# A change to a kernel

A Trainium2 kernel in raw Bass. Each change is traced through the code before it is run; then its result is given, and at the end why.

## The inputs

From the reference program:

~~~python
D_MODEL = 1024
BATCH = 1
SEQ = 512
DEPTH = 2
N_MIXERS = 4
D_FF = 2816
NORM_EPS = 1e-6
N_SUBLAYERS = 3
N_ADA = 3 * N_SUBLAYERS
POOL_WINDOWS = (2, 4, 8, 16)
POOL_GROUP = D_MODEL // len(POOL_WINDOWS)
POOL_MAX_W = max(POOL_WINDOWS)
FOX_HEADS = 16
FOX_HEAD_DIM = D_MODEL // FOX_HEADS
FOX_BLOCK = 128
S5_GROUP = 16
S5_GROUPS = D_MODEL // S5_GROUP
S5_STATE = 64
S5_DT_MIN = 1e-3
S5_DT_MAX = 1e-1
CONV_WIDTH = 3
LAYERS_PER_MIXER = tuple(len(range(m, DEPTH, N_MIXERS)) for m in range(N_MIXERS))
N_BRANCH = 4
BRANCH_WIDTH = 256
MLA_HEADS = 4
MLA_Q_LORA = 384
MLA_KV_LORA = 128
MLA_NOPE = 64
MLA_ROPE = 32
MLA_V = 64
FNET_GROUPS = 4
FNET_GROUP_DIM = 64
DIFF_HEADS = 4
DIFF_HEAD_DIM = 32
HGRN_HEADS = 4
HGRN_KEY_DIM = 64
HGRN_VAL_DIM = 64
HGRN_CHUNK = 64
D_FF_2 = -(-8 * D_MODEL // (3 * 256)) * 256
ROPE_THETA = 10000.0
Q_BLOCK = 128
EPS = 1e-6
IN_TOTAL = sum(IN_WIDTHS)
_drawn_inputs = setup_inputs
def setup_inputs(seed=0):
    out = dict(first_inputs(seed))
    for name, value in second_inputs(seed + 1).items():
        if name != "x":
            out[name + "_2"] = value
    return out
def setup_inputs(seed=0):
    import zlib
    import numpy as np
    out = dict(_drawn_inputs(seed))
    spreads = {}
    factors = {'norm_g': 3.896,
     'pool_scale': 3.194,
     'fox_q_gain': 8.0,
     'fox_k_gain': 8.0,
     'ln_mix_2': 3.004,
     'mla_g_qa_2': 8.0,
     'mla_g_kva_2': 8.0,
     'mla_g_qn_2': 8.0,
     'mla_g_kn_2': 8.0,
     'diff_g_qn_2': 8.0,
     'diff_g_kn_2': 8.0,
     'diff_g_sub_2': 33.15,
     'hgrn_g_on_2': 30.564,
     'ln_ffn_2': 4.047,
     'diff_lk2_2': 3.165}
    for name, (base, spread) in spreads.items():
        noise = np.random.default_rng([zlib.crc32(name.encode()), seed]).standard_normal(out[name].shape)
        drawn = base * np.exp(spread * noise) if base else spread * noise
        out[name] = jnp.asarray(drawn.astype(out[name].dtype))
    for name, factor in factors.items():
        out[name] = (out[name] * factor).astype(out[name].dtype)
    return out
~~~

## The kernel

This version passes the check below. Parts that the changes do not touch are left out, as marked.

~~~python
from contextlib import ExitStack
import numpy as np
import concourse.bass as bass
from concourse import mybir
F32 = mybir.dt.float32
F32R = mybir.dt.float32r
BF16 = mybir.dt.bfloat16
U8 = mybir.dt.uint8
ALU = mybir.AluOpType
ACT = mybir.ActivationFunctionType
AX = mybir.AxisListType
P = 128
S = 512
# ... lines 14 to 21 left out
WORDS = 8 * P
# ... lines 23 to 39 left out
CONST = {"ident": 0, "ones": P, "blk64": 2 * P, "blk32": 3 * P, "rot32": 4 * P, "rot96": 5 * P, "mask": 6 * P,
         "dft": 7 * P}
NCONST = 9 * P
class Tally:
    def __init__(self):
# ... lines 45 to 49 left out
        self.z = 0
        self.square = 0
        self.item = 0
        self.block = 0
        self.head = 0
        self.opair = 0
        self.qk = 0
        self.turn = 0
# ... lines 58 to 63 stand in the diff
        self.table = ""
        self.level = 0
def build(nc, A, out):
    ctx = ExitStack()
    with ctx:
        def sem(name):
            return ctx.enter_context(nc.semaphore(name))
        base = (nc.sbuf_base + 31) // 32 * 32
# ... lines 72 to 81 left out
        CH = S * 4
# ... lines 83 to 106 left out
        sg = at("sg", [P, 2 * S], F32, "pairs")
        prod = at("prod", [P, 2 * S], F32, "pairs", 2 * CH)
# ... lines 109 to 119 left out
        ident, ones, blk64, blk32, rot32, rot96, mask = (
            consts[:, CONST[c]:CONST[c] + P] for c in ("ident", "ones", "blk64", "blk32", "rot32", "rot96", "mask"))
# ... lines 122 to 140 left out
        bank = [ctx.enter_context(nc.psum_tensor(f"bank{i}", [P, S], F32)) for i in range(8)]
# ... lines 142 to 190 left out
        grstd_ready = sem("grstd_ready")
        gnormed = sem("gnormed")
# ... lines 193 to 196 left out
        turned = sem("turned")
# ... lines 198 to 200 left out
        qk_ready = sem("qk_ready")
# ... lines 202 to 205 left out
        fox_pt_dve = sem("fox_pt_dve")
        gate_steps = sem("gate_steps")
        v_turned = sem("v_turned")
        v_ready = sem("v_ready")
        cum_ready = sem("cum_ready")
        part_done = sem("part_done")
        mix_loaded = [sem(f"mix_loaded{i}") for i in range(2)]
        rope_loaded = sem("rope_loaded")
# ... lines 214 to 219 stand in the diff
        rot_done = sem("rot_done")
        roped = sem("roped")
        split_hi = sem("split_hi")
        split_ready = sem("split_ready")
        hinit_ready = sem("hinit_ready")
        hkeys_ready = sem("hkeys_ready")
        hfac_ready = sem("hfac_ready")
        hscored = sem("hscored")
# ... lines 228 to 241 left out
        def chunk(t, i, n=1):
            if isinstance(i, int):
                return t[:, i * S:(i + n) * S]
            return t[:, bass.ds(i * S, n * S)]
# ... lines 246 to 260 left out
        def weights(u, step):
# ... lines 262 to 265 left out
            at_ = slice(side * WORDS, (side + 1) * WORDS)
            return w_hi[:, at_], w_lo[:, at_]
        def rbuf(i, rows):
            return chunk((sg, prod)[i % 4 // 2], i % 2)[0:rows]
        def wk(i, m=1):
            return work[:, i * S:(i + m) * S]
        def rk(i):
            return work_r[:, i * S:(i + 1) * S]
        POOL_H, POOL_T, POOL_BAND = 0, 8, 24
        POOL_Y = bank[4:8] + bank[4:8]
        def pool_band(k, part):
            at_, width = POOL_BAND * S + k // 2 * (2 * P + 16) + part * P, P if part < 2 else 2 ** (k // 2 + 1) - 1
            return work[:, at_:at_ + width]
# ... lines 279 to 309 left out
        def fox_high(kind, c):
            return rk((FOX_QH if kind == "q" else FOX_KH) + c % 2)
        def fox_low(kind, c):
            return rk(FOX_AT[kind] + c % 2)
        fox_cum_parts = rk(FOX_CUM + 1)
# ... lines 315 to 319 left out
        def branch_out(e, c):
            first = 4 * ((e + 1) % 2)
            return chunk(o_parts, first + c), chunk(o_parts, first + 2 + c)
# ... lines 323 to 331 left out
        MLA_UQ, MLA_UKV, MLA_Q, MLA_K, MLA_V, MLA_P = 14, 17, 5, 9, 18, 20
        DIFF_V, DIFF_ROPE, DIFF_O, DIFF_P = 6, 8, 10, 12
# ... lines 334 to 336 left out
        rope_m = (ex(4), ex(5))
        rope_d = (wk(DIFF_ROPE), wk(DIFF_ROPE + 1))
# ... lines 339 to 346 left out
        def mla_norms(l):
            qa, kva = VEC["mla_g_qa"] + 3 * l, VEC["mla_g_kva"] + l
            return [dict(srcs=[wk(0), wk(1), wk(2)], ones=ones, rows=P, scale=1.0 / 384,
                         outs=[(wk(c), wk(c), vec[:, qa + c:qa + c + 1]) for c in range(3)]),
                    dict(srcs=[wk(3)], ones=ones, rows=P, scale=1.0 / P, outs=[(wk(3), wk(3), vec[:, kva:kva + 1])])]
        def mla_head_norms(l):
            return [dict(srcs=[wk(c)], ones=ones, rows=96, scale=1.0 / 96,
                         outs=[(wk(c), wk(c), sgain[:, 1:2] if c < MLA_K else sgain[:, 4:5])])
                    for c in list(range(MLA_Q, MLA_Q + 4)) + list(range(MLA_K, MLA_K + 4))]
# ... lines 356 to 362 stand in the diff
                          v=[token_rows(MLA_V, t)[:, h * 64:(h + 1) * 64] for t in range(TB)]) for h in range(4)]
            return dict(heads=heads, p=lambda h, a: wk(MLA_P + 4 * (h % 2), 4), pt=lambda kc: ex(kc),
                        split=lambda c: branch_out(1, c), plain=None)
        def diff_norms(l):
            kn = vec[:, VEC["diff_kn"] + l:VEC["diff_kn"] + l + 1]
# ... lines 368 to 375 stand in the diff
            def parts_of(c, m):
                return diff_hi[c][rows(m)], rk(c)[rows(m)]
            heads = [dict(maps=[(parts_of(m // 4, m), parts_of(2 + m // 4, m)) for m in (2 * h, 2 * h + 1)],
                          v=[token_rows(DIFF_V, t)[:, h * 64:(h + 1) * 64] for t in range(TB)]) for h in range(4)]
            return dict(heads=heads, p=lambda h, a: wk(DIFF_P + 8 * (h % 2) + 4 * a, 4),
                        pt=lambda kc: ex(kc), split=None, plain=lambda c: wk(DIFF_O + c), neglam=neglam[:, 0:1])
        diff_sub_norms = [dict(srcs=[wk(DIFF_O + c)], ones=blk64, rows=P, scale=1.0 / 64,
                               outs=[(wk(DIFF_O + c), wk(DIFF_O + c), sgain[:, 3:4])]) for c in range(2)]
        def hgrn_norms(l):
            g = vec[:, VEC["hgrn_on"] + l:VEC["hgrn_on"] + l + 1]
            return [dict(srcs=[wk(H_OUT + c)], ones=blk64, rows=P, scale=1.0 / 64,
# ... lines 387 to 448 left out
        def _(sp):
# ... lines 450 to 520 left out
            def load_tables(l):
# ... lines 522 to 527 left out
                for i in range(2):
                    sp.dma_start(rope_m[i][0:96], A["rope_m"][i]).then_inc(mix_loaded[l], 16)
# ... lines 530 to 568 left out
        def _(pool):
            n = Tally()
            def add_squares():
                if n.norm == N_NORMS:
                    return
                for d in range(DC - 1):
                    e = (DC - 1) * n.norm + d
                    pool.wait_ge(sq_ready, n.xchunk + d + 1)
                    if d == 0:
                        if n.norm:
                            pool.wait_ge(stat_ready, n.norm)
                        nc.gpsimd.tensor_copy(ssum[:], chunk(sq, d % 2)).then_inc(ss_added, 1)
                    else:
                        pool.wait_ge(ss_added, e)
                        nc.gpsimd.tensor_tensor(ssum[:], ssum[:], chunk(sq, d % 2), ALU.add).then_inc(ss_added, 1)
# ... lines 584 to 596 left out
        def _(act):
# ... lines 598 to 611 left out
            def squares(d, i=0, per=0):
# ... lines 613 to 628 left out
                nc.scalar.activation(chunk(sq, d % 2), chunk(x, d + per * i), ACT.Square).then_inc(sq_ready, 1)
# ... lines 630 to 636 left out
            def shifted(high, k, shift):
                bias = shift[:, k:k + 1]
                if k == 0:
                    (first, rest), (t_first, t_rest) = halves(high, 0), halves(sg, 0)
# ... lines 641 to 646 left out
                nc.scalar.activation(high, chunk(sg, k % 2), ACT.Identity, bias=bias).then_inc(h_hi_ready, 1)
            def normed(shift):
                for k in range(DC):
                    shifted(chunk(h_hi, k), k, shift)
            def ffn(i):
                def step_in(j):
                    for c in range(4):
# ... lines 654 to 656 left out
                        if c % 2 == 0:
# ... lines 658 to 660 left out
                            nc.scalar.activation(chunk(sg, p % 2), GATE[p % 2][:], ACT.Silu).then_inc(silu_ready, 1)
                        else:
                            act.wait_ge(prod_ready, 2 * j + p + 1)
                            nc.scalar.activation(chunk(a_hi, 2 * j + c // 2), chunk(prod, p % 2), ACT.Copy) \
# ... lines 665 to 710 left out
            def roots(items):
                table("natural_log_exp_and_others")
                for g in range(0, len(items), 4):
                    group = items[g:g + 4]
                    for k, it in enumerate(group):
                        n.square += len(it["srcs"])
                        act.wait_ge(gsum_done, n.square)
                        if n.item + k >= 4:
                            act.wait_ge(gnormed, n.item + k - 3)
                        nc.scalar.activation(rbuf(n.item + k, it["rows"]), bank[4 + (n.item + k) % 2][0:it["rows"], :],
                                             ACT.Ln, scale=it["scale"], bias=eps[0:it["rows"], 0:1]) \
                            .then_inc(gln_ready, 1)
                    for k, it in enumerate(group):
                        r = rbuf(n.item + k, it["rows"])
                        act.wait_ge(gln_ready, n.item + k + 1)
                        nc.scalar.activation(r, r, ACT.Exp, scale=-0.5).then_inc(grstd_ready, 1)
                    n.item += len(group)
            def split_roped(r, first, last):
# ... lines 729 to 735 stand in the diff
                    for k in blocks:
                        e = h * mp * TB + k
                        a, b = k // TB, k % TB
                        col = (h % 2) * 8 + k
                        if h >= 2 and k == 0:
                            act.wait_ge(turned, n.turn + 4 * (h - 1))
                        act.wait_ge(nmax_ready, n.block + e + 1)
                        nc.scalar.activation(at_["p"](h, a)[:, b * S:(b + 1) * S], SCORES[(n.block + e) % 3][:], ACT.Exp,
                                             bias=nmax[:, col:col + 1],
                                             accum_out=rsum[:, col:col + 1]).then_inc(exp_ready, 1)
                def copies(h, kcs):
                    for kc in kcs:
                        t = n.turn + 4 * h + kc
                        act.wait_ge(turned, t + 1)
                        if h >= 1:
                            act.wait_ge(head_done, n.head + h)
                        nc.scalar.activation(at_["pt"](kc)[:], TURNS[t % 2][:], ACT.Copy).then_inc(pt_ready[t % 2], 1)
                def output_high(h):
                    act.wait_ge(head_done, n.head + h + 1)
                    if at_["split"]:
                        dst, src = at_["split"](h // 2)[0], bank[3][:]
                    else:
                        dst, src = at_["plain"](h // 2)[:, 0:S // 2], bank[3][:, 0:S // 2]
                    nc.scalar.activation(dst, src, ACT.Copy).then_inc(o_hi_ready, 1)
                first, middle, rest = scored_at(mp)
                exps(0, range(mp * TB))
                fill(fills)
# ... lines 763 to 768 stand in the diff
                    copies(h, (2, 3))
                    if not last:
                        exps(h + 1, rest)
                    if h % 2:
                        output_high(h)
                    if not last or tail:
                        fill(fills + h + 1)
# ... lines 776 to 788 left out
            def pool_mixer():
                act.dma_start(wk(POOL_BAND, 3)[:, 0:4 * (2 * P + 16)], A["pool_band"]).then_inc(band_loaded, 16)
                base = (n.norm - 1) * DC
                def turned(k):
                    act.wait_ge(h_turned, k + 1)
                    nc.scalar.activation(wk(POOL_T + k), bank[k % 2][:], ACT.Copy).then_inc(h_turned_copied, 1)
                def high(k):
                    act.wait_ge(pooled, k + 1)
                    nc.scalar.activation(chunk(h_hi, k), bank[2 + k % 2][:], ACT.Copy).then_inc(pooled_hi_ready, 1)
                for k in range(DC):
                    shifted(wk(POOL_H + k), k, shift_of(1))
                    if k >= 1:
                        turned(k - 1)
# ... lines 802 to 807 left out
                turned(DC - 1)
# ... lines 809 to 816 left out
            def fox():
# ... lines 818 to 830 left out
                def inverse_root(kind, c):
                    item = 2 * c + (kind == "k")
                    act.wait_ge(gsum_done, item + 1)
                    if item >= 4:
                        act.wait_ge(gnormed, item - 3)
                    r = rbuf(item, P)
                    nc.scalar.activation(r, fox_bank(kind, c)[:], ACT.Ln, scale=1.0 / 64, bias=eps[:, 0:1]) \
                        .then_inc(gln_ready, 1)
                    act.wait_ge(gln_ready, item + 1)
                    nc.scalar.activation(r, r, ACT.Exp, scale=-0.5).then_inc(grstd_ready, 1)
                def high(kind, c):
                    act.wait_ge(gnormed, 2 * c + (kind == "k") + 1)
# ... lines 843 to 866 left out
                def split_out(c):
                    act.wait_ge(head_done, 2 * c + 2)
                    nc.scalar.activation(chunk(o_hi, c), bank[7][:], ACT.Copy).then_inc(o_hi_ready, 1)
# ... lines 870 to 873 left out
                nc.scalar.activation(prod[0:16, 0:S], prod[0:16, 0:S], ACT.Exp).then_inc(gate_steps, 1)
                act.wait_ge(gate_steps, 2)
                nc.scalar.activation(prod[0:16, 0:S], prod[0:16, 0:S], ACT.Ln, bias=ones[0:16, 0:1]) \
# ... lines 877 to 909 left out
                n.item += 2 * DC
# ... lines 911 to 923 left out
            def splits(srcs, e):
# ... lines 925 to 969 left out
            def mix(l):
# ... lines 971 to 982 left out
                splits([wk(FNET_O + c) for c in range(2)], 0)
# ... lines 984 to 986 left out
                branch_high(MLA_FILL)
                roots(mla_norms(l))
                fill(MLA_FILL)
                parts([kr_turned[0:96]])
                parts([wk(MLA_Q + h)[0:96] for h in range(4)])
                parts([wk(MLA_K + h)[0:64] for h in range(4)])
                roots(mla_head_norms(l)[0:4])
                parts([token_rows(MLA_V, t) for t in range(TB)])
                roots(mla_head_norms(l)[4:8])
                act.wait_ge(kr_roped, l + 1)
                for h in range(4):
# ... lines 998 to 1009 stand in the diff
                for c in range(5):
                    project("diff", c, wk(c))
                roots(diff_norms(l)[0:2])
                project("diff", 5, wk(5))
                branch_high(DIFF_FILL)
# ... lines 1015 to 1024 stand in the diff
                act.wait_ge(gnormed, n.item)
                splits([wk(DIFF_O + c) for c in range(2)], 2)
                for c in H_ORDER[1:6]:
                    project("hgrn", c, wk(c), func=ACT.Sigmoid)
                n.table = ""
                for c in H_ORDER[6:]:
                    project("hgrn", c, wk(c))
# ... lines 1032 to 1039 left out
                splits([wk(H_OUT + c) for c in range(2)], 3)
                def merged_high(d):
                    act.wait_ge(merged_ready, (MERGES - DC) * (l + 1) - DC + d + 1)
                    nc.scalar.activation(chunk(m_hi, d), wk(MERGED + d), ACT.Copy, scale=0.5).then_inc(m_hi_ready, 1)
# ... lines 1044 to 1058 left out
            for d in range(DC):
# ... lines 1060 to 1064 left out
                else:
                    nc.scalar.activation(chunk(x, d), bank[d % 4][:], ACT.Copy).then_inc(x_written, 1)
# ... lines 1067 to 1089 left out
        def _(dve):
            n = Tally()
            chain = [0]
            def link(ins):
                chain[0] += 1
                ins.then_inc(dve_chain, 1)
                dve.wait_ge(dve_chain, chain[0])
# ... lines 1097 to 1105 left out
            def ada_add(m, v=0):
# ... lines 1107 to 1115 left out
                else:
                    dve.wait_ge(ada_added, v * ADA_PER_VEC + u - 1)
                    nc.vector.scalar_tensor_tensor(acc, w, cond[:, k:k + 1], acc, ALU.mult, ALU.add) \
                        .then_inc(ada_added, 1)
            def ada_finish(v=0):
# ... lines 1121 to 1125 left out
                nc.vector.tensor_tensor(dst, MODS[:, 0:DC], b, ALU.add).then_inc(mod_ready, 1)
            def norm(s):
                if s < 6:
# ... lines 1129 to 1131 left out
                    link(nc.vector.scalar_tensor_tensor(gain[:], mod[:, (v + 1) * DC:(v + 2) * DC], 1.0,
                                                        vec[:, g:g + DC], ALU.add, ALU.mult))
# ... lines 1134 to 1138 left out
                def low(k):
# ... lines 1140 to 1146 left out
                    if k == 0:
                        for half, (lo, t, hi) in enumerate(zip(halves(h_lo, 0), halves(sg, 0), halves(h_hi, 0))):
                            dve.wait_ge((h_hi_half, h_hi_ready)[half], (n.norm, e)[half] + 1)
                            ins = nc.vector.scalar_tensor_tensor(lo, t, shift[:, 0:1], hi.bitcast(F32), ALU.add,
# ... lines 1151 to 1154 left out
                    nc.vector.scalar_tensor_tensor(chunk(h_lo, k), chunk(sg, k % 2), shift[:, k:k + 1],
                                                   chunk(h_hi, k).bitcast(F32), ALU.add, ALU.subtract) \
                        .then_inc(h_ready, 1)
                for k in range(DC):
                    if k >= 2:
                        dve.wait_ge(h_hi_ready if s == 1 else h_ready, n.norm * DC + k - 1)
                    if k == 0:
                        for half, (t, xk, r) in enumerate(zip(halves(sg, 0), halves(x, 0), halves(rstd, 0))):
# ... lines 1163 to 1165 left out
                    else:
                        nc.vector.scalar_tensor_tensor(chunk(sg, k % 2), chunk(x, k), g[:, k:k + 1], rstd[:],
# ... lines 1168 to 1173 left out
            def pool_low(k):
                dve.wait_ge(pooled_hi_ready, k + 1)
                nc.vector.tensor_tensor(chunk(h_lo, k), bank[2 + k % 2][:], chunk(h_hi, k).bitcast(F32), ALU.subtract) \
                    .then_inc(h_ready, 1)
            def coefficients(s):
                if s < 6:
# ... lines 1180 to 1182 left out
                    link(nc.vector.tensor_scalar(coef[:], mod[:, v * DC:(v + 1) * DC], 1.0, half, ALU.add, ALU.mult))
                else:
                    link(nc.vector.memset(coef[:], 1.0))
            def residual(d, y, i=0, per=0):
                cd = coef[:, d + per * i:d + per * i + 1]
                if d + per * i == DC - 1:
                    for half, (xd, yd) in enumerate(zip(halves(x, DC - 1), (y[:, 0:S // 2], y[:, S // 2:S]))):
                        nc.vector.scalar_tensor_tensor(xd, yd, cd, xd, ALU.mult, ALU.add) \
                            .then_inc((x_half, x_written)[half], 1)
                    return
                nc.vector.scalar_tensor_tensor(chunk(x, d + per * i), y, cd, chunk(x, d + per * i),
                                               ALU.mult, ALU.add).then_inc(x_written, 1)
            def ffn(i, s):
                def step_in(j, ada):
# ... lines 1197 to 1200 left out
                    for c in range(4):
# ... lines 1202 to 1204 left out
                        if c % 2:
# ... lines 1206 to 1209 left out
                            nc.vector.tensor_tensor(chunk(prod, p % 2), chunk(sg, p % 2), UP[p % 2][:], ALU.mult) \
# ... lines 1211 to 1214 left out
                        if c % 2:
                            dve.wait_ge(a_hi_ready, 2 * j + p + 1)
                            nc.vector.tensor_tensor(chunk(a_lo, 2 * j + c // 2), chunk(prod, p % 2),
                                                    chunk(a_hi, 2 * j + c // 2).bitcast(F32),
# ... lines 1219 to 1246 left out
            def square(it, a):
# ... lines 1248 to 1251 left out
                nc.vector.tensor_tensor(chunk(sq, q % 2)[0:rows], it["srcs"][a][0:rows], it["srcs"][a][0:rows],
                                        ALU.mult).then_inc(gsq_ready, 1)
                n.square += 1
            def split_low(src, hi, lo):
                dve.wait_ge(qk_hi_ready, n.qk + 1)
                nc.vector.tensor_tensor(lo, src, hi.bitcast(F32), ALU.subtract).then_inc(qk_ready, 1)
                n.qk += 1
# ... lines 1259 to 1265 left out
            def fill(f):
# ... lines 1267 to 1269 left out
                nc.vector.scalar_tensor_tensor(wk(MERGED + f) if f < DC else gs[:], gs[:], 1.0, bank[7][:], ALU.add,
                                               ALU.mult).then_inc(gated_ready, 1)
                next_weights("gate", f)
                if f >= DC:
# ... lines 1274 to 1278 left out
                    nc.vector.tensor_tensor(m, m, gs[:], ALU.add).then_inc(merged_ready, 1)
# ... lines 1280 to 1284 left out
                        square(it, a)
            def normalise(items):
                for it in items:
                    r = rbuf(n.item, it["rows"])
                    dve.wait_ge(grstd_ready, n.item + 1)
                    for dst, src, gn in it["outs"]:
                        ins = nc.vector.scalar_tensor_tensor(dst[0:it["rows"]], src[0:it["rows"]],
# ... lines 1292 to 1298 stand in the diff
                    for k in range(mp * TB):
                        e = h * mp * TB + k
                        col = (h % 2) * 8 + k
                        dve.wait_ge(score_ready, n.block + e + 1)
                        nc.vector.tensor_reduce(nmax[:, col:col + 1], SCORES[(n.block + e) % 3][:], AX.X, ALU.max,
                                                negate=True).then_inc(nmax_ready, 1)
                def weights(h):
# ... lines 1306 to 1308 left out
                    if mp == 2:
                        link(nc.vector.tensor_scalar(rinv[:, col + 4:col + 8], rinv[:, col + 4:col + 8],
                                                     at_["neglam"], None, ALU.mult))
                    for b in range(TB):
                        p = at_["p"](h, 0)[:, b * S:(b + 1) * S]
# ... lines 1314 to 1316 left out
                        else:
                            p2 = at_["p"](h, 1)[:, b * S:(b + 1) * S]
                            link(nc.vector.tensor_scalar(p2, p2, rinv[:, col + 4 + b:col + 5 + b], None, ALU.mult))
                            nc.vector.scalar_tensor_tensor(p, p, rinv[:, col + b:col + b + 1], p2, ALU.mult, ALU.add) \
                                .then_inc(p_scaled, 1)
                def output_low(h):
                    dve.wait_ge(o_hi_ready, n.opair + h // 2 + 1)
                    if at_["split"]:
                        hi, lo_ = at_["split"](h // 2)
                        ins = nc.vector.tensor_tensor(lo_, bank[3][:], hi.bitcast(F32), ALU.subtract)
                    else:
                        ins = nc.vector.tensor_copy(at_["plain"](h // 2)[:, S // 2:S], bank[3][:, S // 2:S])
                    ins.then_inc(o_ready, 1)
# ... lines 1330 to 1338 stand in the diff
                if tail:
                    fill(fills + len(heads))
                n.block += TB * mp * len(heads)
                n.turn += TB * len(heads)
                n.head += len(heads)
                n.opair += len(heads) // 2
            def pool_mixer(s):
# ... lines 1346 to 1360 left out
                convert(4)
                product(3)
                convert(5)
                n.unit += 4
            def splits(srcs, e):
                for c, src in enumerate(srcs):
                    dve.wait_ge(split_hi, n.split + c + 1)
# ... lines 1368 to 1384 stand in the diff
                nc.vector.tensor_tensor(neglam[:, 1:2], vec[:, a + 2:a + 3], vec[:, a + 3:a + 4], ALU.mult) \
                    .then_inc(lam_steps, 1)
            def layer_scalars(l):
                init = 0.8 - 0.6 * float(np.exp(-0.3 * l))
                for col, name, f in ((1, "mla_qn", 96.0 ** -0.5), (2, "diff_qn", 32.0 ** -0.5),
                                     (3, "diff_sub", 1.0 - init)):
                    link(nc.vector.tensor_scalar(sgain[:, col:col + 1], vec[:, VEC[name] + l:VEC[name] + l + 1], f,
# ... lines 1392 to 1397 left out
                link(nc.vector.tensor_scalar(neglam[:, 0:1], neglam[:, 0:1], -init, None, ALU.add))
# ... lines 1399 to 1401 left out
                else:
                    link(nc.vector.tensor_tensor(lb[:, 0:4], lbw[:, 12:16], lbw[:, 4:8], ALU.mult))
                    link(nc.vector.tensor_scalar(lb[:, 4:8], lb[:, 0:4], -1.0, 1.0, ALU.mult, ALU.add))
            def gates(l):
                for c in range(4):
                    f = wk(H_F + c)
                    link(nc.vector.tensor_scalar(f, f, lb[:, 4 + c:5 + c], lb[:, c:c + 1], ALU.mult, ALU.add))
                link(nc.vector.tensor_scalar(wk(H_K, 4), wk(H_F, 4), -1.0, 1.0, ALU.mult, ALU.add))
# ... lines 1410 to 1454 left out
            def mix(l, s):
# ... lines 1456 to 1461 left out
                splits([wk(FNET_O + c) for c in range(2)], 0)
# ... lines 1463 to 1482 left out
                branch_low(MLA_FILL)
                normalise([latents, compressed])
                fill(MLA_FILL)
# ... lines 1486 to 1488 left out
                link(nc.vector.tensor_tensor(t, t, mla_ropes["sin"][64:96], ALU.mult))
                link(nc.vector.tensor_tensor(kr, kr, mla_ropes["cos"][64:96], ALU.mult))
                nc.vector.tensor_tensor(kr, kr, t, ALU.add).then_inc(kr_roped, 1)
# ... lines 1492 to 1495 left out
                dve.wait_ge(z_ready, n.z + 8)
                squares(heads[4:6])
                normalise(heads[0:4])
                squares(heads[6:8])
                n.z += 12
                dve.wait_ge(gnormed, n.item)
                ropes(mla_ropes, 0, 2)
# ... lines 1503 to 1514 stand in the diff
                dve.wait_ge(z_ready, n.z + 4)
                squares(norms[0:2])
                next_weights("diff", 4)
                squares(norms[2:4])
                next_weights("diff", 5)
                branch_low(DIFF_FILL)
                n.z += 6 + TB
# ... lines 1522 to 1532 stand in the diff
                next_weights("hgrn", H_ORDER[0])
                splits([wk(DIFF_O + c) for c in range(2)], 2)
                for c in H_ORDER[1:4]:
                    next_weights("hgrn", c)
                n.z += 4
                dve.wait_ge(z_ready, n.z)
                gates(l)
                next_weights("hgrn", H_ORDER[4])
                nc.vector.tensor_tensor(wk(H_SUM, 2), wk(H_K, 2), wk(H_K + 2, 2), ALU.add).then_inc(hinit_ready, 1)
# ... lines 1542 to 1559 left out
                dve.wait_ge(gnormed, n.item)
# ... lines 1561 to 1563 left out
                splits([wk(H_OUT + c) for c in range(2)], 3)
                def merged_low(d):
                    dve.wait_ge(m_hi_ready, DC * l + d + 1)
                    nc.vector.scalar_tensor_tensor(chunk(m_lo, d), wk(MERGED + d), 0.5, chunk(m_hi, d).bitcast(F32),
# ... lines 1568 to 1577 left out
            def fox(s):
                def low_weights(kind, c):
                    convert(fox_unit[kind, c] + 2)
                def squared(kind, c):
# ... lines 1582 to 1586 left out
                    nc.vector.tensor_tensor(chunk(sq, q % 2), src, src, ALU.mult).then_inc(gsq_ready, 1)
                def normed(kind, c):
                    item = 2 * c + (kind == "k")
                    dve.wait_ge(grstd_ready, item + 1)
                    gn = sgain[:, 0:1] if kind == "q" else vec[:, VEC["fox_k"]:VEC["fox_k"] + 1]
                    nc.vector.scalar_tensor_tensor(fox_raw(kind, c), fox_raw(kind, c), gn, rbuf(item, P), ALU.mult,
                                                   ALU.mult).then_inc(gnormed, 1)
                def low(src, hi, lo):
                    dve.wait_ge(qk_hi_ready, n.qk + 1)
                    nc.vector.tensor_tensor(lo, src, hi.bitcast(F32), ALU.subtract).then_inc(qk_ready, 1)
                    n.qk += 1
# ... lines 1598 to 1619 left out
                def split_out(c):
                    dve.wait_ge(o_hi_ready, c + 1)
                    nc.vector.tensor_tensor(chunk(o_lo, c), bank[7][:], chunk(o_hi, c).bitcast(F32),
# ... lines 1623 to 1628 left out
                link(nc.vector.tensor_scalar(f, f, vec[0:16, VEC["fox_b"]:VEC["fox_b"] + 1], None, ALU.add))
                link(nc.vector.tensor_scalar(prod[0:16, S:2 * S], f, -1.0, None, ALU.mult))
                nc.vector.tensor_tensor(prod[0:16, 0:S], f, prod[0:16, S:2 * S], ALU.min).then_inc(gate_steps, 1)
# ... lines 1632 to 1634 left out
                link(nc.vector.scalar_tensor_tensor(f, f, 0.0, prod[0:16, 0:S], ALU.min, ALU.subtract))
                link(nc.vector.memset(prod[0:16, S:2 * S], 1.0))
                link(nc.vector.memset(fox_cum_parts.bitcast(F32), 0.0))
                nc.vector.tensor_tensor_scan(cum, prod[0:16, S:2 * S], f, 0.0, ALU.mult, ALU.add).then_inc(cum_ready, 1)
# ... lines 1639 to 1674 left out
                n.item += 2 * DC
# ... lines 1676 to 1698 left out
            link(nc.vector.tensor_tensor(lbw[:, 0:4], lbw[:, 4:8], lbw[:, 8:12], ALU.add))
# ... lines 1700 to 1702 left out
            for k in range(DC):
# ... lines 1704 to 1706 left out
                else:
                    dve.wait_ge(ada_first_added, k)
                    ins = nc.vector.scalar_tensor_tensor(ada_first_acc[:], ada_first[:, k], cond[:, k:k + 1],
                                                         ada_first_acc[:], ALU.mult, ALU.add)
# ... lines 1711 to 1714 left out
            nc.vector.tensor_tensor(mod[:, 0:ADA_FIRST * DC], MODS[:, 0:ADA_FIRST * DC],
                                    vec[:, VEC["ada_b"]:VEC["ada_b"] + ADA_FIRST * DC], ALU.add) \
# ... lines 1717 to 1735 left out
        def _(pe):
            n = Tally()
            def products(dst, rel, ks, hi, lo, first, last, i=0, per=STAGES, cols=P, col=0, more=False):
# ... lines 1739 to 1741 left out
                for a, k in enumerate(ks):
                    at_ = a * cols + col
                    wh, wl = high[:, at_:at_ + P], low[:, at_:at_ + P]
                    nc.tensor.matmul(dst, wh, chunk(hi, k), start=first and a == 0, stop=False)
                    nc.tensor.matmul(dst, wh, chunk(lo, k), start=False, stop=False)
                    ins = nc.tensor.matmul(dst, wl, chunk(hi, k), start=False, stop=last and a == len(ks) - 1)
                if not more:
                    ins.then_inc(unit_done, 1)
            def first_pair(dsts, cols=(P, P)):
                u = n.unit
                pe.wait_ge(w_lo_ready, u + 2)
                for k in range(DC):
                    pe.wait_ge(h_ready, (n.norm - 1) * DC + k + 1)
                    for a, dst in enumerate(dsts):
                        high, low = weights(u + a, 0)
                        wh, wl = (t[:, k * cols[a]:k * cols[a] + P] for t in (high, low))
                        nc.tensor.matmul(dst, wh, chunk(h_hi, k), start=k == 0, stop=False)
                        nc.tensor.matmul(dst, wh, chunk(h_lo, k), start=False, stop=False)
                        ins = nc.tensor.matmul(dst, wl, chunk(h_hi, k), start=False, stop=k == DC - 1)
# ... lines 1761 to 1822 left out
            def free_bank():
                at_ = n.z - n.zbase
                if n.z:
                    pe.wait_ge(z_ready, n.z - 3 if at_ >= 4 else n.zbase)
                if at_ == 3:
                    pe.wait_ge(o_ready, n.opair)
                n.z += 1
                return bank[at_ % 4]
# ... lines 1831 to 1862 left out
            def stat(it, a):
                rows, q = it["rows"], n.square
                pe.wait_ge(gsq_ready, q + 1)
                if a == 0 and n.item >= 2:
                    pe.wait_ge(gln_ready, n.item - 1)
                nc.tensor.matmul(bank[4 + n.item % 2][0:rows, :], it["ones"][0:rows, 0:rows], chunk(sq, q % 2)[0:rows],
                                 start=a == 0, stop=a == len(it["srcs"]) - 1).then_inc(gsum_done, 1)
                n.square += 1
                if a == len(it["srcs"]) - 1:
                    n.item += 1
            def attention(at_, l, fills, tail=False):
                heads = at_["heads"]
# ... lines 1875 to 1890 left out
                def turn(h, kc):
# ... lines 1892 to 1894 left out
                    for b in range(TB):
                        ins = nc.tensor.transpose(TURNS[t % 2][:, b * P:(b + 1) * P],
                                                  at_["p"](h, 0)[:, b * S + kc * P:b * S + (kc + 1) * P], ident)
                    ins.then_inc(turned, 1)
                def weigh(h, kc):
# ... lines 1900 to 1902 left out
                    ins = nc.tensor.matmul(bank[3][rows:rows + 64, :], heads[h]["v"][kc], at_["pt"](kc),
                                           start=kc == 0, stop=kc == TB - 1)
                    if kc == TB - 1:
                        ins.then_inc(head_done, 1)
                scores(0, first)
                gate(fills, 0, 4)
                scores(0, middle)
                gate(fills, 4, DC)
                scores(0, rest)
                branch(l, fills)
# ... lines 1913 to 1918 stand in the diff
                        gate(fills + h + 1, 0, cut)
                    pe.wait_ge(p_scaled, (n.head + h + 1) * TB)
                    turn(h, 0)
                    turn(h, 1)
                    if filled:
                        gate(fills + h + 1, cut, DC)
                    if not last:
# ... lines 1926 to 1935 left out
                    if filled:
                        branch(l, fills + h + 1)
# ... lines 1938 to 1952 left out
            def pool_mixer():
# ... lines 1954 to 1962 left out
                def window(k):
# ... lines 1964 to 1967 left out
                    tail = 2 ** (k // 2 + 1) - 1
                    for t in range(TB):
# ... lines 1970 to 1972 left out
                        if t:
                            ins = nc.tensor.matmul(dst[:, t * P:t * P + tail], wk(POOL_T + k)[:, (t - 1) * P:t * P],
# ... lines 1975 to 1997 left out
            def ropes(r, first, last):
                for xc in r["chunks"][first:last]:
                    if n.rot >= 4:
                        pe.wait_ge(roped, n.rot - 3)
                    nc.tensor.matmul(bank[n.rot % 4][0:r["rows"], :], r["rot"], xc, start=True, stop=True) \
                        .then_inc(rot_done, 1)
                    n.rot += 1
                    n.qk += 1
# ... lines 2006 to 2052 left out
            def mix(l):
# ... lines 2054 to 2069 left out
                for c in range(2):
                    def emit(b):
                        for m in range(2 * TB):
                            sin, t = m // TB, m % TB
                            ins = nc.tensor.matmul(b[:], wk(FNET_A + t)[:, c * 256 + sin * P:c * 256 + sin * P + P],
                                                   wk(FNET_SEQ + 4 * sin + t), start=m == 0, stop=m == 2 * TB - 1)
# ... lines 2076 to 2085 left out
                fill(l, MLA_FILL)
                pe.wait_ge(kr_gained, l + 1)
                part(lambda b: nc.tensor.matmul(b[0:96, :], rot96[64:96, 0:96], kr, start=True, stop=True))
                pe.wait_ge(gnormed, n.item)
# ... lines 2090 to 2101 left out
                gate(MLA_FILL + 1, 0, 2)
# ... lines 2103 to 2108 left out
                gate(MLA_FILL + 1, 2, 4)
                stats(heads[6:8])
                gate(MLA_FILL + 1, 4, DC)
                pe.wait_ge(z_ready, n.z)
                pe.wait_ge(gnormed, n.item - 4)
                ropes(mla_ropes, 0, 4)
                branch(l, MLA_FILL + 1)
                gate(MLA_FILL + 2)
# ... lines 2117 to 2124 stand in the diff
                    project("diff", c)
                norms = diff_norms(l)
                stats(norms[0:2])
                project("diff", 5)
                pe.wait_ge(z_ready, n.z)
                token_major([wk(4), wk(5)])
                stats(norms[2:4])
                gate(DIFF_FILL)
                pe.wait_ge(z_ready, n.z)
                pe.wait_ge(gnormed, n.item)
                ropes(diff_ropes, 0, 4)
# ... lines 2136 to 2143 stand in the diff
                stats(diff_sub_norms)
                for c in H_ORDER[1:]:
                    project("hgrn", c)
                gate(H_FILL, 0, 4)
                pe.wait_ge(z_ready, n.z)
                token_major([wk(H_I), wk(H_I + 1)])
                gate(H_FILL, 4, DC)
                branch(l, H_FILL)
# ... lines 2152 to 2163 left out
            def fox():
# ... lines 2165 to 2174 left out
                def stat(kind, c):
                    item = 2 * c + (kind == "k")
                    pe.wait_ge(gsq_ready, item + 1)
                    nc.tensor.matmul(fox_bank(kind, c)[:], blk64, chunk(sq, item % 2), start=True, stop=True) \
# ... lines 2179 to 2185 left out
                def scores(c):
                    pe.wait_ge(qk_ready, 4 + 2 * c)
                    def term(b, r, t):
                        dst, width = fox_scores(b, r), (b + 1) * P
                        at_ = slice(r * 64, r * 64 + 64)
                        q_hi, q_lo = (part[at_, b * P:(b + 1) * P] for part in (fox_high("q", c), fox_low("q", c)))
                        k_hi, k_lo = (part[at_, 0:width] for part in (fox_high("k", c), fox_low("k", c)))
# ... lines 2193 to 2269 left out
                n.item += 2 * DC
# ... lines 2271 to 2274 left out
                n.qk += 2 * DC + 2
# ... lines 2276 to 2350 left out
MLA_FILL, DIFF_FILL, H_FILL, H_DENSE = 0, 8, 16, 24
FIRST_FILLS = (MLA_FILL, DIFF_FILL, H_FILL, MERGES)
# ... lines 2353 to 2356 left out
for at_, step_ in enumerate(STAGE_ORDER):
    if step_[0] in ("fox", "mix") or step_[0] == "ffn" and step_[1] >= 2:
        OWN_UNITS.add(sum(UNITS_OF[s_[0]] for s_ in STAGE_ORDER[:at_]) + 1)
# ... lines 2360 to 2383 left out
def constants():
# ... lines 2385 to 2393 left out
    rot = -1.0 * ((i[:, None] == i[None] + 16) & first[None]) + ((i[:, None] == i[None] - 16) & ~first[None])
    put("rot32", rot)
    rot96 = rot.copy()
    rot96[:64] = rot96[:, :64] = rot96[96:] = rot96[:, 96:] = 0
    put("rot96", rot96)
# ... lines 2399 to 2401 left out
    put("dft", np.concatenate([np.cos(f) * scale, np.sin(f) * scale], 1))
    t = np.arange(S)
    g = 2 * np.pi * (t[:, None] * t[None] % S) / S
    seq = np.stack([np.cos(g), -np.sin(g)]).astype(np.float32)
# ... lines 2406 to 2412 left out
    cos, sin = np.tile(np.cos(ang), (2, 1)), np.tile(np.sin(ang), (2, 1))
    rope_m = np.stack([np.concatenate([np.ones((64, S)), cos]), np.concatenate([np.zeros((64, S)), sin])])
    rope_d = np.stack([np.tile(cos, (4, 1)), np.tile(sin, (4, 1))])
    masks = [(i[:, None] // (2 * h) == i[None] // (2 * h)) & (i[:, None] // h != i[None] // h)
             for h in (64, 32, 16, 8, 4, 2, 1)] + [i[:, None] == i[None]]
    return {"consts": c, "dft_seq": seq, "pool_band": np.concatenate(bands, 1).astype(np.float32), "rope_m": rope_m.astype(np.float32),
            "rope_d": rope_d.astype(np.float32), "hgrn_mask": np.concatenate(masks, 1).astype(np.float32)}
# ... lines 2420 to 2435 left out
~~~

## The check

Each version is built for the chip and then run in the instruction-level simulator with its race detector on. The run must end, and the outputs must be finite and agree with the reference within bounds. A version can fail by a data race, a semaphore race, a deadlock, NaN or inf, wrong values, a read of memory that it has not written, or a refusal by the build. The simulator fills memory that was never written with NaN and refuses most reads of bytes that still belong to an earlier tile.

## Change 1, to the kernel above

~~~diff
--- before.py
+++ after.py
@@ -58,6 +58,7 @@
         self.split_o = 0
         self.part = 0
         self.rot = 0
+        self.taken = 0
         self.split = 0
         self.merge = 0
         self.zbase = 0
@@ -214,6 +215,7 @@
         lam_steps = sem("lam_steps")
         lb_steps = sem("lb_steps")
         kr_placed = sem("kr_placed")
+        rot_taken = sem("rot_taken")
         kr_gained = sem("kr_gained")
         kr_roped = sem("kr_roped")
         kr_copied = sem("kr_copied")
@@ -356,7 +358,8 @@
         kr, kr_turned = wk(4)[64:96], wk(MLA_P)
         mla_ropes = dict(chunks=[wk(MLA_Q + h)[0:96] for h in range(4)],
                          splits=[(wk(MLA_Q + h)[0:96], rk(h)[0:96], rk(MLA_Q + h)[0:96]) for h in range(4)],
-                         rot=rot96[0:96, 0:96], turned=wk(MLA_P + 1, 2), cos=rope_m[0][0:96], sin=rope_m[1][0:96], rows=96)
+                         rot=rot96[0:96, 0:96], turned=[wk(MLA_P + 1), wk(MLA_P + 2), chunk(sg, 0), chunk(sg, 1)],
+                         cos=rope_m[0][0:96], sin=rope_m[1][0:96], rows=96)
         mla_keys = [(wk(MLA_K + h)[0:96], rk(13 + h)[0:96], rk(MLA_K + h)[0:96]) for h in range(4)]
         def mla_attention():
             heads = [dict(maps=[((rk(h)[0:96], rk(MLA_Q + h)[0:96]), (rk(13 + h)[0:96], rk(MLA_K + h)[0:96]))],
@@ -368,8 +371,9 @@
             return [dict(srcs=[wk(c)], ones=blk32, rows=P, scale=1.0 / 32,
                          outs=[(wk(c), wk(c), sgain[:, 2:3] if c < 2 else kn)]) for c in range(4)]
         diff_hi = (rk(4), rk(5), extra_r[:, 4 * S:5 * S], extra_r[:, 5 * S:6 * S])
-        diff_ropes = dict(chunks=[wk(c) for c in range(4)], splits=[(wk(c), diff_hi[c], rk(c)) for c in range(4)],
-                         rot=rot32, turned=sg, cos=rope_d[0], sin=rope_d[1], rows=P)
+        diff_ropes = dict(chunks=[wk(c) for c in (0, 2, 1, 3)], splits=[(wk(c), diff_hi[c], rk(c)) for c in (0, 2, 1, 3)],
+                         rot=rot32, turned=[chunk(t, i) for t in (sg, prod) for i in range(2)],
+                         cos=rope_d[0], sin=rope_d[1], rows=P)
         def diff_attention():
             def rows(m):
                 return slice((m % 4) * 32, (m % 4) * 32 + 32)
@@ -729,7 +733,7 @@
                 for src, hi, _ in r["splits"][first:last]:
                     n.rot += 1
                     split_high(roped, n.rot, src, hi)
-            def attention(at_, fills, tail=False):
+            def attention(at_, fills, late, tail=False):
                 heads = at_["heads"]
                 mp = len(heads[0]["maps"])
                 def exps(h, blocks):
@@ -763,6 +767,8 @@
                 for h in range(len(heads)):
                     last = h + 1 == len(heads)
                     copies(h, (0, 1))
+                    if h == 0:
+                        split_roped(late, 2, 4)
                     if not last:
                         exps(h + 1, first)
                         exps(h + 1, middle)
@@ -998,12 +1004,12 @@
                     ins = nc.scalar.activation(wk(MLA_K + h)[64:96], kr, ACT.Copy)
                 ins.then_inc(kr_copied, 1)
                 fill(MLA_FILL + 1)
-                split_roped(mla_ropes, 0, 4)
+                split_roped(mla_ropes, 0, 2)
                 for h, (src, hi, _) in enumerate(mla_keys):
                     split_high(gnormed, n.item - 3 + h, src, hi)
                 fill(MLA_FILL + 2)
                 fill(MLA_FILL + 3)
-                attention(mla_attention(), MLA_FILL + 4)
+                attention(mla_attention(), MLA_FILL + 4, mla_ropes)
                 for i in range(2):
                     act.dma_start(rope_d[i], A["rope_d"][i]).then_inc(rope_loaded, 16)
                 n.zbase = n.z
@@ -1015,10 +1021,10 @@
                 parts([token_rows(DIFF_V, t) for t in range(TB)])
                 roots(diff_norms(l)[2:4])
                 fill(DIFF_FILL)
-                split_roped(diff_ropes, 0, 4)
+                split_roped(diff_ropes, 0, 2)
                 fill(DIFF_FILL + 1)
                 fill(DIFF_FILL + 2)
-                attention(diff_attention(), DIFF_FILL + 3, tail=True)
+                attention(diff_attention(), DIFF_FILL + 3, diff_ropes, tail=True)
                 roots(diff_sub_norms)
                 n.zbase = n.z
                 project("hgrn", H_ORDER[0], wk(H_ORDER[0]), func=ACT.Sigmoid)
@@ -1292,7 +1298,7 @@
                                                              gn[0:it["rows"]], r, ALU.mult, ALU.mult)
                     ins.then_inc(gnormed, 1)
                     n.item += 1
-            def attention(at_, fills, tail=False):
+            def attention(at_, fills, late, tail=False):
                 heads = at_["heads"]
                 mp = len(heads[0]["maps"])
                 def maxima(h):
@@ -1330,9 +1336,14 @@
                 maxima(0)
                 for h in range(len(heads)):
                     weights(h)
+                    if h == 0:
+                        ropes_late(late)
                     if h and h % 2 == 0:
                         output_low(h - 1)
                     fill(fills + h)
+                    if h == 0:
+                        for i in (2, 3):
+                            split_low(*late["splits"][i])
                     if h + 1 < len(heads):
                         maxima(h + 1)
                 output_low(len(heads) - 1)
@@ -1368,17 +1379,31 @@
                     hi, lo = branch_out(e, c)
                     nc.vector.tensor_tensor(lo, src, hi.bitcast(F32), ALU.subtract).then_inc(split_ready, 1)
                 n.split += len(srcs)
+            def sines(r, i):
+                dve.wait_ge(rot_done, n.rot + 1)
+                ins = nc.vector.tensor_tensor(r["turned"][i][0:r["rows"]], bank[n.rot % 4][0:r["rows"], :], r["sin"],
+                                              ALU.mult)
+                n.rot += 1
+                return ins
             def ropes(r, first, last):
                 for i in range(first, last):
-                    xc, t = r["chunks"][i], chunk(r["turned"], i % 2)[0:r["rows"]]
-                    dve.wait_ge(rot_done, n.rot + 1)
-                    link(nc.vector.tensor_tensor(t, bank[n.rot % 4][0:r["rows"], :], r["sin"], ALU.mult))
+                    xc, t = r["chunks"][i], r["turned"][i][0:r["rows"]]
+                    link(sines(r, i))
                     link(nc.vector.tensor_tensor(xc, xc, r["cos"], ALU.mult))
                     nc.vector.tensor_tensor(xc, xc, t, ALU.add).then_inc(roped, 1)
-                    n.rot += 1
                     if i > first:
                         split_low(*r["splits"][i - 1])
                 split_low(*r["splits"][last - 1])
+            def take_late(r):
+                for i in (2, 3):
+                    sines(r, i).then_inc(rot_taken, 1)
+                n.taken += 2
+            def ropes_late(r):
+                dve.wait_ge(rot_taken, n.taken)
+                for i in (2, 3):
+                    xc, t = r["chunks"][i], r["turned"][i][0:r["rows"]]
+                    link(nc.vector.tensor_tensor(xc, xc, r["cos"], ALU.mult))
+                    nc.vector.tensor_tensor(xc, xc, t, ALU.add).then_inc(roped, 1)
             def layer_products(l):
                 a = VEC["lam"] + 4 * l
                 link(nc.vector.tensor_tensor(neglam[:, 0:1], vec[:, a:a + 1], vec[:, a + 1:a + 2], ALU.mult))
@@ -1503,12 +1528,12 @@
                 dve.wait_ge(kr_copied, l + 1)
                 normalise(heads[4:8])
                 fill(MLA_FILL + 1)
-                ropes(mla_ropes, 2, 4)
+                take_late(mla_ropes)
                 for key in mla_keys:
                     split_low(*key)
                 fill(MLA_FILL + 2)
                 fill(MLA_FILL + 3)
-                attention(mla_attention(), MLA_FILL + 4)
+                attention(mla_attention(), MLA_FILL + 4, mla_ropes)
                 for c in range(4):
                     next_weights("diff", c)
                 norms = diff_norms(l)
@@ -1522,11 +1547,12 @@
                 normalise(norms)
                 dve.wait_ge(gnormed, n.item)
                 dve.wait_ge(rope_loaded, 32 * (l + 1))
-                ropes(diff_ropes, 0, 4)
+                ropes(diff_ropes, 0, 2)
+                take_late(diff_ropes)
                 fill(DIFF_FILL)
                 fill(DIFF_FILL + 1)
                 fill(DIFF_FILL + 2)
-                attention(diff_attention(), DIFF_FILL + 3, tail=True)
+                attention(diff_attention(), DIFF_FILL + 3, diff_ropes, tail=True)
                 dve.wait_ge(o_ready, n.opair)
                 squares(diff_sub_norms)
                 normalise(diff_sub_norms)
@@ -1913,6 +1939,8 @@
                 for h in range(len(heads)):
                     last = h + 1 == len(heads)
                     filled = not last or tail
+                    if h == 1:
+                        pe.wait_ge(qk_ready, n.qk)
                     if not last:
                         scores(h + 1, first)
                     if filled and cut:
@@ -2117,8 +2145,10 @@
                 n.qk += 4
                 branch(l, MLA_FILL + 2)
                 fill(l, MLA_FILL + 3)
-                pe.wait_ge(roped, n.rot)
-                pe.wait_ge(qk_ready, n.qk)
+                pe.wait_ge(roped, n.rot - 2)
+                n.taken += 2
+                pe.wait_ge(rot_taken, n.taken)
+                pe.wait_ge(qk_ready, n.qk - 2)
                 attention(mla_attention(), l, MLA_FILL + 4)
                 n.zbase = n.z
                 for c in range(5):
@@ -2136,8 +2166,10 @@
                 branch(l, DIFF_FILL)
                 fill(l, DIFF_FILL + 1)
                 fill(l, DIFF_FILL + 2)
-                pe.wait_ge(roped, n.rot)
-                pe.wait_ge(qk_ready, n.qk)
+                pe.wait_ge(roped, n.rot - 2)
+                n.taken += 2
+                pe.wait_ge(rot_taken, n.taken)
+                pe.wait_ge(qk_ready, n.qk - 2)
                 attention(diff_attention(), l, DIFF_FILL + 3, tail=True)
                 n.zbase = n.z
                 project("hgrn", H_ORDER[0])
~~~

### Trace

1. The diff, hunk by hunk.
 - `Tally` gains `taken`, and a semaphore `rot_taken` is added.
 - `mla_ropes["turned"]` becomes a list: `wk(MLA_P + 1)`, `wk(MLA_P + 2)`, `sg` chunks 0 and 1.
 - `diff_ropes` takes chunks and splits in the order (0, 2, 1, 3), with turned buffers in `sg` and `prod`.
 - ACT `attention` takes `late` and calls `split_roped(late, 2, 4)` after `copies(0, (0, 1))`. Its early splits shrink to 0..2 in both mixers.
 - DVE `attention` calls `ropes_late` after `weights(0)`, and two `split_low` after `fill(fills)`. `sines`, `take_late` and `ropes_late` are new.
 - DVE `mix` calls `take_late` for MLA after `fill(MLA_FILL + 1)`, and for diff after `ropes(diff_ropes, 0, 2)`.
 - PE waits on full `qk_ready` at h == 1. Before attention it waits on `roped` n.rot-2, `rot_taken` and `qk_ready` n.qk-2.

2. Do the first two heads need a late part? MLA head h reads `rk(h)` and `rk(MLA_Q + h)`. Loop trip h = 0 scores heads 0 and 1 only, so chunks 0 and 1 suffice. Trip h = 1 scores head 2, after `pe.wait_ge(qk_ready, n.qk)`. In diff, heads 0 and 1 have maps m = 0..3, so m // 4 = 0 and they read parts 0 and 2. The new order makes exactly 0 and 2 early; heads 2 and 3 read parts 1 and 3. The permutation is consistent because chunks and splits share it.

3. Counts of `qk_ready`. MLA in DVE order: two early queries, four keys, two late queries. PE has added 4 in `ropes` and 4 for keys. Its n.qk-2 therefore means early queries and all keys, and n.qk adds the late two. In diff: two early, two late, PE adds 4. ACT's `split_high` order is early, keys, late, the same as DVE's `split_low` order, so the n-th `qk_hi_ready` belongs to the n-th subtraction.

4. Counts of `roped` and `rot_done`. First layer MLA: `sines` for 0 and 1 in `ropes`, 2 and 3 in `take_late`; n.rot ends at 4. `roped` goes to 2, then 4 in `ropes_late`. PE waits for 2 with n.rot = 4. Diff: rotations 4..7 wait `roped` >= 1..4, all reached by the end of MLA's attention. PE then waits `roped` 6. Next layer starts at n.rot = 8 and waits 5 upwards, also reached. ACT's n.rot advances 2 + 2, so its thresholds for late splits are 3, 4 and 7, 8.

5. Banks 2 and 3 hold the late rotations. PE increments n.taken to 2, then 4, 6, 8 before each `rot_taken` wait, and DVE adds two increments per `take_late`. Attention cannot overwrite either bank before its `sines` has completed. `rot_taken` has one producer queue and never clears, so no other increment meets its thresholds.

6. Deadlock at h = 0? DVE: `weights(0)`, `ropes_late`, `fill(fills)`, `split_low`, `maxima(1)`. ACT: `exps(0)`, `fill(fills)`, `copies(0, (0, 1))`, late splits, `exps(1)`. PE: scores for head 1, in diff a gate part, wait `p_scaled`, two turns. PE's gate for fills+1 needs DVE's `fill(fills)` at most, which precedes the blocking `split_low`. The turns then release ACT's copies, whose successors release `split_low`. PE at h = 1 waits for those subtractions, while neither needs PE at h = 1. No cycle appears.

7. Late operands. `ropes_late` waits `rot_taken` n.taken before reading `turned`, closing the read after write that the Trainium skill's Vector engine page says a DRAIN does not close. `link` orders the cosine product before the sum. The normalised chunk was covered by `dve.wait_ge(gnormed, n.item)` before the early ropes; PE's read of it is over at `rot_done`.

8. Lifetimes. MLA probabilities occupy wk(20)..wk(27); the early turned buffers wk(21), wk(22) are finished by `roped` n.rot-2, and the late ones sit in `sg`. Cosine and sine stay in ex(4), ex(5), while `pt` uses ex(0)..ex(3). ACT writes extra_r chunks 4 and 5 in diff after its own late MLA splits waited on `roped`. `rope_d` goes into wk(8), wk(9), issued by ACT after attention. In diff, probabilities begin at wk(12), so wk(8), wk(9) survive.

9. Does `rbuf` meet the `sg` and `prod` buffers? ACT's next `roots` follows its late split, hence follows `ropes_late`'s reads. Diff's `take_late` follows `gnormed` n.item. MLA's `take_late` follows `normalise(heads[4:8])`, whose last two items may read `sg`, and no printed wait on their `gnormed` stands between. Is that a race? Both are DVE instructions, the read earlier. The intervening `fill` multiplies on the same engine. The Trainium skill says the DVE queue is strict FIFO and the next op does not start until the pipe empties, with the stale hazard stated for reads after writes. The passing `norm` does wait on DVE's own `h_ready` before rewriting `sg`, which suggests such ordering can matter to the author. `fill`'s waits and the detector's rule for this pair are left out, so a small doubt remains.

10. Legality. The new operands are fp32 SBUF tiles or one PSUM input, 96 or 128 partitions from 0. `chunk(sg, i)[0:96]` fits [P, 2 * S]. Each `sines` has one PSUM and one SBUF input. Nothing grows in SBUF; one semaphore is added.

11. Weighing. Counts, order and bank releases close. The riskiest new access is the late `sines` holding `sg` across the start of attention: it is closed toward ACT by `split_roped(late, 2, 4)` waiting on `roped`, and toward the banks by `pe.wait_ge(rot_taken, n.taken)`. The unclosed remainder is the same-engine write after read in step 9, which would show as a data race. The forecast is a pass.

Verdict before the run: it passes the check (chance of passing: 73 in 100).

### Result

The version failed with a data race.

~~~text
RaceCondition: Single-core race (core 0)
WRITE(sg_64) without proper synchronization with prior op READ(sg_64) which is DVE instruction #1257, but this WRITE is only synchronized with DVE instructions through #1252.
Prior Instruction I-8187 : DVE TensorScalarPtr wait:S[grstd_ready]>=25 out=[dt.float32@work_54_set+5632:[[22528, 96], [1, 512]]] in=[dt.float32@work_54_set+5632:[[22528, 96], [1, 512]], dt.float32@sgain_74_set+4:[[8, 96], [1, 1]], dt.float32@sg_64_set:[[1024, 96], [1, 512]]] op0=AluOpType.mult reverse0=False op1=AluOpType.mult reverse1=False apply_transpose=False is_tensor_scalar_addr=False is_scalar_tensor_tensor=True is_tensor_tensor_scan=False negate_second_output=False  update:S[gnormed]++1
Current Instruction I-8198 : DVE TensorTensor wait:S[rot_done]>=3 out=[dt.float32@sg_64_set:[[1024, 96], [1, 512]]] in=[dt.float32@bank2_set:[[512, 96], [1, 512]], dt.float32@extra_89_set+2560:[[3072, 96], [1, 512]]] op=AluOpType.mult  update:S[rot_taken]++1
~~~

## Trying a fix

Step 9 found it: the `work` offset 5632 is `wk(11)`, the third key, and `grstd_ready` >= 25 marks item 24, whose `rbuf` is `sg` chunk 0. The late `sines` overwrites that chunk without any wait on the reader's `gnormed`. Diff's `take_late` already has that wait.

~~~diff
--- before.py
+++ after.py
@@ -1529,4 +1529,5 @@
                 normalise(heads[4:8])
                 fill(MLA_FILL + 1)
+                dve.wait_ge(gnormed, n.item)
                 take_late(mla_ropes)
                 for key in mla_keys:
~~~

All increments that the wait needs come from `normalise(heads[4:8])`, already issued on the same queue, so it cannot deadlock. It covers every normalising read, whichever of `sg` and `prod` an item uses in either layer. No count or address changes. What remains is a second fault that the first hid, in the late splits or in a left-out user of `sg` or `prod`; the printed waits cover those that can be traced. Chance of passing: 83 in 100.

The patched version passed the check.

The run confirms that the added wait closes the reported pair; the version was not run on a chip. The patch cures the fault and keeps the change whole. The forecast's "All increments that the wait needs come from `normalise(heads[4:8])`" is false: in the first mix layer 22 of the 26 were earlier, and an earlier wait had covered them.

## Why change 1 failed

For this detector, DVE queue order does not order a write after a read; a waited semaphore does. The rule comes from the message and the passing run. Before the change MLA's `turned=wk(MLA_P + 1, 2)` kept its ropes out of the buffers that `rbuf` uses.

On a chip, harm is unlikely: the Trainium skill calls the DVE queue strict FIFO, the item 25 read stands between, and the stale data it measured is read after write.

The trace in hindsight. Step 9 found the exact pair, "whose last two items may read `sg`", and asked whether it was a race, then let it pass. It took FIFO order and the pipe drain as protection the detector would accept. The item numbers were not computed: 24 and 25 give `sg` chunks 0 and 1 exactly, so in the first mix layer "may" was a certainty on every schedule.

Step 9 also left out that an instruction which is not held can start before the drain ends. Step 11 then ranked a sure reuse of the same bytes below an access that it had itself found closed. Step 2 is wrong in a detail that does not change its outcome: head 0 is scored by the calls `scores(0, first)`, `scores(0, middle)` and `scores(0, rest)` ahead of the loop, and trip h = 0 scores head 1 alone.

The printed code showed the answer. Except for `s == 1`, `norm` waits on the DVE's own `h_ready` before rewriting `sg` from `k >= 2` on. The diff ropes, which already used `sg`, follow `dve.wait_ge(gnormed, n.item)`. The `gnormed` wait before MLA's early ropes stands ahead of `normalise(heads[4:8])`, at a count of 22, and cannot cover items 24 and 25.

To carry over. When a change moves a scratch operand that the DVE writes into a buffer that the DVE has read, compute which slot the last reads used, and look for a wait on those reads' own increments or on an increment ordered after them; this detector does not accept DVE queue order for a write after a read.
